# A change to a kernel

A Trainium2 kernel in raw Bass. Each change is traced through the code before it is run; then its result is given, and at the end why.

## The inputs

From the reference program:

~~~python
D_MODEL = 1024
BATCH = 1
SEQ = 1024
DEPTH = 1
DEC_BATCH = 8
DEC_SEQ = 4
PAST_LEN = 4096
PAGE_SIZE = 128
EPS = 1e-6
M_HEADS = 4
M_HD = 128
M_DIM = M_HEADS * M_HD
M_CONV = 4
M_CHUNK = 64
N_HEADS = 8
N_KV = 2
N_HPG = N_HEADS // N_KV
N_HD = 64
N_DIM = N_HEADS * N_HD
CMP_BLK = 32
SEL_BLK = 64
TOPK = 16
WINDOW = 512
SEL_QBLK = 64
WIN_QBLK = 128
FORCE_SCORE = 1e4
NB = 32
MAX_DIST = 1024
MEM_LEN = 256
X_HEADS = 4
X_HD = D_MODEL // X_HEADS
D_FF = 2816
F_CONV = 3
IN_SIZES = (M_DIM, M_DIM, M_HEADS, M_HEADS, M_DIM, N_DIM, 2 * N_KV * N_HD, 2 * N_KV * N_HD, 2 * N_KV * N_HD, 3 * N_HEADS, D_MODEL, D_MODEL)
IN_DIM = 3 * M_DIM + 2 * M_HEADS + N_DIM + 6 * N_KV * N_HD + 3 * N_HEADS + 2 * D_MODEL
kernel_name = 'hybrid_mlstm_nsa_decoder_step'
~~~

The reference program's inputs, by name, type and shape:

~~~text
x_prompt: float32 [1, 1024, 1024]
x_sample: float32 [8, 4, 1024]
mem_prompt: float32 [1, 256, 1024]
cache_nsa_kv: float32 [1, 320, 128, 4, 2, 64]
cache_win_kv: float32 [1, 8, 512, 2, 2, 64]
state_mlstm_C: float32 [1, 8, 4, 128, 128]
state_mlstm_n: float32 [1, 8, 4, 128]
state_mlstm_m: float32 [1, 8, 4]
state_mlstm_conv: float32 [1, 8, 3, 512]
state_ffn_conv: float32 [1, 8, 2, 2816]
cache_mem_kv: float32 [1, 8, 256, 2, 4, 256]
page_table: int32 [8, 32]
rel_bias: float32 [32, 8]
norms: float32 [1, 6, 1024]
w_in: float32 [1, 1024, 4896]
m_gate_b: float32 [1, 2, 4]
m_conv_w: float32 [1, 4, 512]
m_conv_b: float32 [1, 512]
m_wq: float32 [1, 4, 128, 128]
m_wk: float32 [1, 4, 128, 128]
m_norm: float32 [1, 4, 128]
cmp_w1: float32 [1, 2, 2048, 64]
cmp_w2: float32 [1, 2, 64, 64]
cmp_pe: float32 [1, 2, 32, 64]
w_up_m: float32 [1, 512, 1024]
w_up_n: float32 [1, 512, 1024]
w_out: float32 [1, 1024, 1024]
x_wq: float32 [1, 1024, 1024]
x_wkv: float32 [1, 1024, 2048]
x_wo: float32 [1, 1024, 1024]
f_wu: float32 [1, 1024, 2816]
f_wg: float32 [1, 1024, 2816]
f_wd: float32 [1, 2816, 1024]
f_conv_w: float32 [1, 3, 2816]
f_conv_b: float32 [1, 2816]
~~~

## The kernel

This version passes the check below. Parts that the changes do not touch are left out, as marked.

~~~python
from contextlib import ExitStack, contextmanager
import concourse.bass as bass
import numpy as np
from concourse import mybir
F32 = mybir.dt.float32
I32 = mybir.dt.int32
F32R = mybir.dt.float32r
ACT = mybir.ActivationFunctionType
ALU = mybir.AluOpType
AX = mybir.AxisListType
ds = bass.ds
P = 128
D = 1024
KD = D // P
TP = 1024
NTILE = TP // P
NSEQ, TS = 8, 4
NS = NSEQ * TS
T = TP + NS
# ... lines 20 to 23 left out
NH, HD = 8, 64
# ... lines 25 to 28 left out
WIN = 512
PAST, PAGE = 4096, 128
NPAGE = PAST // PAGE
NBUCKET, MAX_DIST = 32, 1024
MEM = 256
# ... lines 34 to 41 left out
Q_XM, Q_QN, Q_KCMP, Q_VCMP, Q_KSEL, Q_KWIN = 0, 4, 8, 9, 10, 11
# ... lines 43 to 60 left out
    def __init__(self, eng, sem, base=0):
        self.eng, self.sem, self.base, self.n = eng, sem, base, 0
    def link(self, ins):
        self.n += 1
        ins.then_inc(self.sem, 1)
        self.eng.wait_ge(self.sem, self.base + self.n)
# ... lines 67 to 73 left out
def stage(nc, name):
    with ExitStack() as outer:
        used = []
        def sem(n):
            used.append(outer.enter_context(nc.semaphore(f"{name}_{n}")))
# ... lines 79 to 84 left out
def rms_norm(nc, name, K, src, gain, out, sq, rstd, ss, load=None, clear=None):
# ... lines 86 to 88 left out
        loaded = [sem(f"loaded{c}") for c in range(KD)]
# ... lines 90 to 125 left out
def residual_norm(nc, name, K, src, gains, g, x, h, sq, rstd, ss, store=None, high=None, low=None, keep=None):
    with stage(nc, name) as (ctx, sem):
        sq_ready, sq_used, rstd_ready, mean_ready, root_ready, scaled, summed, out_ready, stored = map(
# ... lines 129 to 356 left out
        sb = lambda n, s: ctx.enter_context(nc.sbuf_tensor(n, s, F32))
# ... lines 358 to 360 left out
        loaded, staged, steps, conv_ready, stored, act_done = map(
            sem, ("loaded", "staged", "steps", "conv_ready", "stored", "act_done"))
# ... lines 363 to 400 left out
def gates(nc, A, K, tokm, tokn, sm, psum):
    lf, b, a, g, tmp = sm["lf"], sm["b"], sm["a"], sm["g"], sm["tmp"]
    n = NTILE + 1
    with stage(nc, "gates") as (ctx, sem):
        gb = ctx.enter_context(nc.sbuf_tensor("gb", [P, 8], F32))
        loaded, steps, act_steps, cum_ready, og_done = map(sem, ("loaded", "steps", "act_steps", "cum_ready", "og_done"))
# ... lines 407 to 446 left out
def mlstm(nc, A, O, K, hm, tokm, sm, psum):
    with stage(nc, "mlstm") as (ctx, sem):
        sb = lambda n, s: ctx.enter_context(nc.sbuf_tensor(n, s, F32))
# ... lines 450 to 466 left out
        S = {n: sem(n) for n in names}
# ... lines 468 to 483 left out
        def _(act):
            act.wait_ge(S["loaded"], 32)
            with act.Fori(0, NTILE) as i:
# ... lines 487 to 494 left out
                for h in range(MH):
                    nc.scalar.activation(dec[:, h, :], dec[:, h, :], ACT.Exp,
                                         bias=ac[:, h:h + 1]
# ... lines 498 to 528 left out
                nc.tensor.matmul(psum[:, 7, 0:2 * MH], K["last"][:, :], Mb[:, :], start=True, stop=True
                                 ).then_inc(S["last_ready"], 1)
# ... lines 531 to 539 left out
                    last = nc.tensor.transpose(psum[:, 4, h * P:(h + 1) * P], num[:, h, 0:MD], K["ident"][:, :])
# ... lines 541 to 543 left out
                last = nc.tensor.transpose(psum[:, 4, h * P:(h + 1) * P], C[:, h, 0:MD], K["ident"][:, :])
# ... lines 545 to 561 left out
                nc.vector.tensor_tensor(tmp[:, :, :], per_all(K["ident"][:, :]), per_head(a, P), ALU.mult
                                        ).then_inc(S["diag_a_ready"], 1)
# ... lines 564 to 570 left out
                nc.vector.tensor_tensor(tmp[:, :, :], per_all(K["ident"][:, :]), per_head(M[:, :], P), ALU.mult
                                        ).then_inc(S["diag_m_ready"], 1)
# ... lines 573 to 616 left out
def mlstm_sample(nc, A, O, K, hm, tokm, sm, psum):
    with stage(nc, "smlstm") as (ctx, sem):
        sb = lambda n, s: ctx.enter_context(nc.sbuf_tensor("sm_" + n, s, F32))
# ... lines 620 to 639 left out
        S = {n: sem(n) for n in names}
        block = ctx.enter_context(nc.Block())
        last = NTILE
        a, b = sm["a"][0:NS, last, :], sm["b"][0:NS, last, :]
        ones, ident = K["ones"], K["ident"]
# ... lines 645 to 817 left out
NCMP = TP // CB
RAWW = 1920
STRIPW, CSTRIPW, WSTRIPW = TP, NCMP + 4 * (NTILE - 1), WIN + P
def compress_setup(nc, A, K, N, zn, psum):
    with stage(nc, "cmp") as (ctx, sem):
        sb = lambda n, s: ctx.enter_context(nc.sbuf_tensor("cmp_" + n, s, F32))
        pe_in = sb("pe", [P, 2, CB])
        act_out = sb("act", [P, 2, NCMP])
        rel, onehot, rmask, rv = sb("rel", [NBUCKET, NH]), sb("onehot", [NBUCKET, 2048]), sb("rmask", [NH, 2048]), sb("rv", [NH, 2048])
        loaded, layer1_ready, bias_ready, act_ready, layer2_ready, copied, vec_ready, vec_masked, stored = map(sem, (
# ... lines 828 to 830 left out
        def _(sp):
            for dst, src in ((N["w1"][:, :, :, :], A["cmp_w1"]), (N["w2"][:, :, :], A["cmp_w2"]), (pe_in[:, :, :], A["cmp_pe"]),
                             (rel[:, :], A["rel"]), (onehot[:, :], A["onehot"]), (rmask[:, :], A["rmask"])):
                sp.dma_start(dst, src).then_inc(loaded, 16)
            sp.wait_ge(vec_masked, 4)
            sp.dma_start(A["bias_vec"], rv[:, :]).then_inc(stored, 16)
            sp.wait_ge(stored, 16)
        @block.tensor
        def _(pe):
# ... lines 840 to 850 left out
            last.then_inc(layer1_ready, 1)
            pe.wait_ge(act_ready, 2)
# ... lines 853 to 856 left out
        def _(ve):
            ve.wait_ge(loaded, 96)
            for q in range(4):
                ve.wait_ge(vec_ready, q + 1)
                c = slice(q * 512, (q + 1) * 512)
                nc.vector.tensor_tensor(rv[:, c], psum[0:NH, q, :], rmask[:, c], ALU.add).then_inc(vec_masked, 1)
            ve.wait_ge(layer1_ready, 1)
            nc.vector.tensor_copy(N["pb"][:, :], psum[:, 4:6, 0]).then_inc(bias_ready, 1)
# ... lines 865 to 868 left out
        def _(act):
            act.wait_ge(bias_ready, 1)
            for kv in range(2):
                nc.scalar.activation(act_out[:, kv, :], psum[:, 6 + kv, 0:NCMP], ACT.Gelu_apprx_tanh,
                                     bias=N["pb"][:, kv:kv + 1]).then_inc(act_ready, 1)
def nsa_prompt(nc, A, K, N, zn, tokn, gates, on, psum):
    units = [(br, t, g) for t in range(NTILE) for br in BRANCHES for g in range(HEADS_AT_ONCE)]
    U = len(units)
    PER_TILE = len(BRANCHES) * HEADS_AT_ONCE
    NBUF = 4
    def keys(u):
        br, t, _ = units[u]
        if br == CMP:
            return 0, NCMP
        first = 0 if br == SEL else max(0, t - WIN // P)
        return first, (t + 1 - first) * P
    turns = []
    for u in range(U):
        nt = -(-keys(u)[1] // P)
        turns += [(u, k, min(4, nt - k)) for k in range(0, nt, 4)]
    by_unit = [[q for q, x in enumerate(turns) if x[0] == u] for u in range(U)]
    NT = len(turns)
    with stage(nc, "nsap") as (ctx, sem):
        sb = lambda n, s: ctx.enter_context(nc.sbuf_tensor("np_" + n, s, F32))
        raw = sb("raw", [P, 2, RAWW])
        strip, wstrip, cstrip = sb("strip", [P, 2, STRIPW]), sb("wstrip", [P, 2, WSTRIPW]), sb("cstrip", [P, 2, CSTRIPW])
# ... lines 895 to 905 stand in the diff
        def _(sp):
            for p in range(NPAIR):
                if p:
                    sp.wait_ge(S["flipped"], p)
                for g in range(2):
                    h = p + NPAIR * g
                    src = A["bias_vec"][h:h + 1, 0:RAWW]
                    src = bass.AP(tensor=src.tensor, offset=src.offset, ap=[[1, P], [1, RAWW]])
                    sp.dma_start(raw[:, g, :], src).then_inc(S["raw_loaded"], 16)
        @block.tensor
        def _(pe):
            def scores(i, u):
                br, t, g = units[u]
                k0, nk = keys(u)
                if u >= 2:
                    pe.wait_ge(S["logits_ready"], i * U + u - 1)
                hs = slice(g * HD, (g + 1) * HD)
                src = {CMP: N["kcmp"], SEL: zn[:, Q_KSEL - 4, :], SLIDE: zn[:, Q_KWIN - 4, :]}[br]
                for c in range(0, nk, 512):
                    w = min(512, nk - c)
                    last = nc.tensor.matmul(psum[:, 2 * (u % 2) + c // 512, 0:w], qs[hs, t * P:(t + 1) * P],
# ... lines 927 to 934 stand in the diff
                    if q >= 2:
# ... lines 936 to 944 stand in the diff
                k0, nk = keys(u)
                pe.wait_ge(S["copied"], i * NT + by_unit[u][-1] + 1)
                if t >= 2 and br == BRANCHES[0]:
                    pe.wait_ge(S["on_stored"], i * NTILE + t + 1)
                nt = -(-nk // P)
                for j in range(nt):
                    if br == CMP:
                        v = N["vcmp"][0:NCMP, g * HD:(g + 1) * HD]
                    else:
                        c = (N_VSEL if br == SEL else N_VWIN) + g * HD
# ... lines 955 to 958 left out
                last.then_inc(S["pv_ready"], 1)
            with pe.Fori(0, NPAIR) as i:
                pe.wait_ge(S["on_stored"], i * NTILE + 2)
# ... lines 962 to 980 left out
        def _(act):
            def exp(i, u):
                x = pb[:, u % NBUF, 0:keys(u)[1]]
                act.wait_ge(S["max_ready"], i * U + u + 1)
                if u >= NBUF:
                    act.wait_ge(S["inverted"], i * U + u - NBUF + 1)
                nc.scalar.activation(x, x, ACT.Exp, bias=nm[:, u % NBUF:u % NBUF + 1],
                                     accum_out=sums[:, u % NBUF:u % NBUF + 1]).then_inc(S["exp_ready"], 1)
            def copies(i, u):
                if u >= 2:
                    act.wait_ge(S["pv_ready"], i * U + u - 1)
                w = min(P, keys(u)[1])
                for q in by_unit[u]:
                    _, k, n = turns[q]
                    act.wait_ge(S["turn_ready"], i * NT + q + 1)
                    nc.scalar.activation(pt[0:w, u % 2, k:k + n, :], psum[0:w, 4 + q % 2, 0:n * P].rearrange("p (n q) -> p n q", n=n),
                                         ACT.Copy).then_inc(S["copied"], 1)
# ... lines 998 to 1007 left out
        def _(ve):
            def logits(i, u):
                br, t, g = units[u]
                k0, nk = keys(u)
                if br == CMP:
                    bias = cstrip[:, g, 4 * (NTILE - 1 - t):4 * (NTILE - 1 - t) + nk]
                elif br == SEL or t < WIN // P:
                    bias = strip[:, g, (NTILE - 1 - t) * P:TP]
                else:
                    bias = wstrip[:, g, :]
                ve.wait_ge(S["scores_ready"], i * U + u + 1)
                if u >= NBUF:
                    ve.wait_ge(S["turn_ready"], i * NT + by_unit[u - NBUF][-1] + 1)
                x = pb[:, u % NBUF, 0:nk]
                s = psum[:, 2 * (u % 2):2 * (u % 2) + 2, :].rearrange("p a b -> p (a b)")[:, 0:nk]
                nc.vector.tensor_tensor(x, s, bias, ALU.add).then_inc(S["logits_ready"], 1)
                ve.wait_ge(S["logits_ready"], i * U + u + 1)
                nc.vector.tensor_reduce(nm[:, u % NBUF:u % NBUF + 1], x, AX.X, ALU.max, negate=True).then_inc(S["max_ready"], 1)
            def factors(i, u):
                br, t, g = units[u]
                r = rs[:, u % NBUF:u % NBUF + 1]
# ... lines 1029 to 1038 stand in the diff
                                        psum[:, 6 + t % 2, 0:P], 1.0, None, ALU.mult).then_inc(S["on_stored"], 1)
            ve.sem_inc(S["on_stored"], 2)
            with ve.Fori(0, NPAIR) as i:
                nc.vector.tensor_scalar(qs[:, :], zn[:, ds(i, 1), 0:TP].rearrange("p a t -> p (a t)"), CMP_SCALE, None, ALU.mult)
                ch = Chain(ve, S["gates_ready"], 4 * i)
                for g in range(2):
                    ch.link(nc.vector.tensor_copy(gp[:, g, :, :], gates[:, 0:NTILE, ds(3 * (i + NPAIR * g), 3)]))
                for g in range(2):
                    ch.link(nc.vector.tensor_tensor(gp[:, g, 0, CMP:CMP + 1], gp[:, g, 0, CMP:CMP + 1], K["seen"][:, :], ALU.mult))
# ... lines 1048 to 1052 left out
                    nc.vector.tensor_tensor(wstrip[:, g, 0:P], full[:, TP - WSTRIPW:TP - WIN], K["wmask"][:, :], ALU.add)
# ... lines 1054 to 1060 left out
                for u in range(U):
                    if u + 3 < U:
                        logits(i, u + 3)
                    if u + 2 < U:
# ... lines 1065 to 1067 left out
def compress_sample(nc, A, K, N, pages, psum):
    with stage(nc, "cmps") as (ctx, sem):
        sb = lambda n, s: ctx.enter_context(nc.sbuf_tensor("cs_" + n, s, F32))
        kv_in = sb("kv", [P, 2, NPAGE, 2 * PAGE])
        act_out = sb("act", [P, 2, P])
        loaded = [sem("loaded0"), sem("loaded1")]
        loaded_soft = [N["soft"][n] for n in ("c0", "c1")]
# ... lines 1075 to 1086 stand in the diff
                    eng.dma_start(kv_in[:, j, ds(at[e], 1), :].rearrange("p a x -> p (a x)"),
                                  A["pool"][ds(page[e], 1), :, 0:2 * PAGE].rearrange("a p x -> (a p) x")).then_inc(done[j], 16)
# ... lines 1089 to 1111 stand in the diff
                            last = nc.tensor.matmul(psum[:, kv, 0:NB], N["w1"][:, kv, r, :],
                                                    kv_in[:, j, :, kv * PAGE + r:(kv + 1) * PAGE:CB],
                                                    start=(r == 0), stop=(r == CB - 1))
                    last.then_inc(layer1_ready, 1)
                    pe.wait_ge(act_ready, 4 * i + 2 * j + 2)
                    nc.tensor.matmul(psum[:, 2, 0:NB], N["w2"][:, 0, :], act_out[:, 0, :], start=True, stop=True)
                    nc.tensor.matmul(psum[:, 3, 0:P], act_out[:, 1, :], N["w2"][:, 1, :], start=True, stop=True
# ... lines 1119 to 1130 stand in the diff
            with ve.Fori(0, NSEQ // 2) as i:
                for j in range(2):
                    ve.wait_ge(layer2_ready, 2 * i + j + 1)
                    nc.vector.tensor_scalar(N["kc"][:, ds(2 * i + j, 1), :].rearrange("p a x -> p (a x)"), psum[:, 2, 0:NB],
                                            1.0, None, ALU.mult)
                    nc.vector.tensor_scalar(N["vc"][:, ds(2 * i + j, 1), :].rearrange("p a x -> p (a x)"), psum[:, 3, 0:P],
                                            1.0, None, ALU.mult).then_inc(copied, 1)
CMPC, TAILC = 1024, 1152
BW = TAILC + NS
def nsa_sample(nc, A, O, K, N, zn, tokn, gates, pages, on, psum):
    with stage(nc, "nsas") as (ctx, sem):
        sb = lambda n, s: ctx.enter_context(nc.sbuf_tensor("ns_" + n, s, F32))
        qf, qz = sb("qf", [P, 2, P]), sb("qz", [P, NSEQ, P])
        relq, onehot, delta = sb("relq", [P, NH]), sb("onehot", [P, BW]), sb("delta", [P, TS])
        relr = sb("relr", [P, 4, NH, TS])
# ... lines 1146 to 1151 stand in the diff
        ws = sb("ws", [P, WIN + NS])
        pc, pcg = sb("pc", [P, P]), sb("pcg", [P, P])
# ... lines 1154 to 1160 stand in the diff
        S = {n: sem(n) for n in names}
        S.update(N["soft"])
        block = ctx.enter_context(nc.Block())
        CMPJ, WINJ, WTAIL, IMP, SEL0, STAIL = 0, 1, 2, 3, 4, 12
# ... lines 1165 to 1212 stand in the diff
            pe.wait_ge(S["rel_ready"], 1)
            for n, c in enumerate(range(0, BW, 512)):
# ... lines 1215 to 1220 stand in the diff
                def job(n):
                    n += s * NJ
                    if n >= 2:
                        pe.wait_ge(S["score_drained"], n - 1)
                    return psum[:, n % 2, :]
                def per_sequence(n, rhs, w):
# ... lines 1227 to 1229 left out
                    last.then_inc(S["score_ready"], 1)
                per_sequence(CMPJ, lambda b: N["kc"][:, 4 * s + b, :], P)
                pe.wait_ge(S[f"win_loaded{s}"], 64)
                per_sequence(WINJ, lambda b: win[:, b, 0, :], WIN)
                nc.tensor.matmul(job(WTAIL)[:, 0:NS], qf[:, s, :], zn[:, Q_KWIN - 4, TP:T], start=True, stop=True
                                 ).then_inc(S["score_ready"], 1)
                out = job(IMP)
# ... lines 1237 to 1244 stand in the diff
                def turn(n, src, w, k):
                    n += s * NT
                    if n >= 2:
                        pe.wait_ge(S["turn_copied"], n - 1)
                    for j in range(k):
                        last = nc.tensor.transpose(psum[0:w, 2 + n % 2, j * P:(j + 1) * P], src[:, j * w:(j + 1) * w], K["ident"][:, :])
                    last.then_inc(S["turn_ready"], 1)
                def products(n, w, k, value):
                    first, last_job = n == TC, n == TST
                    n += s * NT
                    pe.wait_ge(S["turn_copied"], n + 1)
                    if first:
                        pe.wait_ge(S["out_copied"], s + 1)
                    for j in range(k):
                        for b in range(4):
                            last = nc.tensor.matmul(psum[:, 4 + b, 0:32], value(b, j), pt[0:w, n % 2, j, b * 32:(b + 1) * 32],
                                                    start=first and j == 0, stop=last_job and j == k - 1)
                    last.then_inc(S["pv_ready"], 1)
                pe.wait_ge(S["probs_ready"], 3 * s + 1)
                turn(TC, pcg[:, :], P, 1)
                products(TC, P, 1, lambda b, j: N["vc"][:, 4 * s + b, :])
# ... lines 1266 to 1269 left out
                products(TWT, NS, 1, lambda b, j: tokn[0:NS, NTILE, N_VWIN:N_VWIN + P])
                pe.wait_ge(S["probs_ready"], 3 * s + 3)
                turn(TS0, ss[:, 0:4 * P], P, 4)
# ... lines 1273 to 1280 stand in the diff
        @block.scalar
        def _(act):
            for s in range(2):
                def exp(k, x):
                    act.wait_ge(S["max_ready"], 3 * s + k + 1)
                    nc.scalar.activation(x, x, ACT.Exp, bias=nm[:, k:k + 1], accum_out=sums[:, k:k + 1]).then_inc(S["exp_ready"], 1)
                def gate(k, dst, x):
                    act.wait_ge(S["scale_ready"], 3 * s + k + 1)
                    act.wait_ge(S["exp_ready"], 3 * s + k + 1)
                    nc.scalar.activation(dst, x, ACT.Copy, scale=rs[:, k:k + 1]).then_inc(S["probs_ready"], 1)
                def copy(n, w, k):
                    n += s * NT
                    act.wait_ge(S["turn_ready"], n + 1)
                    if n >= 2:
                        act.wait_ge(S["pv_ready"], n - 1)
                    nc.scalar.activation(pt[0:w, n % 2, 0:k, :], psum[0:w, 2 + n % 2, 0:k * P].rearrange("p (k r) -> p k r", k=k),
                                         ACT.Copy).then_inc(S["turn_copied"], 1)
# ... lines 1298 to 1316 stand in the diff
            nc.vector.tensor_copy(relr[:, 1:4, :, :].rearrange("p b h q -> p b (h q)"),
                                  relr[:, 0, :, :].rearrange("p h q -> p (h q)").unsqueeze(1).to_broadcast([P, 3, NH * TS])
                                  ).then_inc(S["rel_ready"], 1)
# ... lines 1320 to 1332 left out
                last = nc.vector.tensor_copy(qz[:, q, c], qf[:, q // 4, c])
            last.then_inc(S["q_ready"], 1)
            ve.wait_ge(S["bias_ready"], 1)
# ... lines 1336 to 1344 stand in the diff
                    ve.wait_ge(S["score_ready"], n + 1)
                    return psum[:, n % 2, :]
                def most(k, x):
                    nc.vector.tensor_reduce(nm[:, k:k + 1], x, AX.X, ALU.max, negate=True).then_inc(S["max_ready"], 1)
                def scale(k, g):
                    ve.wait_ge(S["exp_ready"], 3 * s + k + 1)
                    ch.link(nc.vector.reciprocal(rs[:, k:k + 1], sums[:, k:k + 1]))
                    if k == 0:
                        ch.link(nc.vector.tensor_scalar(pc[:, :], pc[:, :], rs[:, 0:1], None, ALU.mult))
                        nc.vector.tensor_copy(rs[:, 0:1], gr[:, s, 0:1]).then_inc(S["scale_ready"], 1)
                    else:
                        nc.vector.tensor_tensor(rs[:, k:k + 1], rs[:, k:k + 1], gr[:, s, g:g + 1], ALU.mult).then_inc(S["scale_ready"], 1)
                def drained(ins, n):
                    ins.then_inc(S["score_drained"], 1)
                    ve.wait_ge(S["score_drained"], s * NJ + n + 1)
                if s:
                    ve.wait_ge(S["turn_ready"], NT)
                x = job(CMPJ)
                drained(nc.vector.tensor_tensor(pc[:, :], x[:, 0:P], bias[:, CMPC:CMPC + P], ALU.add), CMPJ)
                most(0, pc[:, :])
                x = job(WINJ)
                drained(nc.vector.tensor_tensor(ws[:, 0:WIN], x, bias[:, WIN:2 * WIN], ALU.add), WINJ)
                ch.link(nc.vector.tensor_tensor(ws[:, 0:TS], ws[:, 0:TS], wmask[:, :], ALU.add))
                x = job(WTAIL)
                drained(nc.vector.tensor_tensor(ws[:, WIN:WIN + NS], x[:, 0:NS], bias[:, TAILC:BW], ALU.add), WTAIL)
# ... lines 1370 to 1374 left out
                drained(nc.vector.tensor_reduce(imp[:, 0:NBLK], x[:, 0:P].rearrange("p (b c) -> p b c", c=SB // CB), AX.X, ALU.add), IMP)
# ... lines 1376 to 1380 left out
                for c in range(8):
# ... lines 1382 to 1385 left out
                    if c < 6:
                        drained(nc.vector.scalar_tensor_tensor(out=out, in0=x3, scalar=bias[:, 0:1], in1=mask,
                                                               op0=ALU.add, op1=ALU.add), SEL0 + c)
                    else:
                        drained(nc.vector.tensor_tensor(ss[:, c * 512:(c + 1) * 512], x, bias[:, (c - 6) * 512:(c - 5) * 512],
# ... lines 1391 to 1393 left out
                drained(nc.vector.tensor_tensor(ss[:, PAST:PAST + NS], x[:, 0:NS], bias[:, TAILC:BW], ALU.add), STAIL)
# ... lines 1395 to 1398 left out
                ve.wait_ge(S["pv_ready"], (s + 1) * NT)
# ... lines 1400 to 1406 left out
def merge(nc, A, h, high, low, hm, on, dst, acc):
    GATE, BRANCH = KD * P, 4 * P
    with stage(nc, "merge") as (ctx, sem):
        sb = lambda n, s: ctx.enter_context(nc.sbuf_tensor("mg_" + n, s, F32))
# ... lines 1411 to 1420 left out
        def weights(i, r):
            at = r * (GATE + BRANCH)
# ... lines 1423 to 1425 left out
        def _(sp):
            for r in range(2):
                for dst_w, src, done in zip((gate_w, branch_w), weights(0, r), (gate_loaded, branch_loaded)):
                    sp.dma_start(dst_w[:, r, :], src).then_inc(done[r], 16)
# ... lines 1430 to 1465 left out
        def _(act):
            for g in range(NG):
                c = slice(g * GW, (g + 1) * GW)
                act.dma_start(h[:, :, c], A["h_spill"][:, :, c]).then_inc(h_loaded[g], 16)
# ... lines 1470 to 1508 left out
def cross_prompt(nc, O, K, qx, mk, mv, ox, psum):
    with stage(nc, "xp") as (ctx, sem):
        sb = lambda n, s: ctx.enter_context(nc.sbuf_tensor("xp_" + n, s, F32))
# ... lines 1512 to 1516 left out
        S = {n: sem(n) for n in names}
# ... lines 1518 to 1525 left out
        def _(pe):
            def scores(i, h):
# ... lines 1528 to 1530 left out
                last.then_inc(S["score_ready"], 1)
            with pe.Fori(0, NTILE) as i:
                pe.wait_ge(S["q_ready"], i + 1)
                scores(i, 0)
                for h in range(XH):
                    if h + 1 < XH:
                        if h >= 1:
                            pe.wait_ge(S["exp_ready"], XH * i + h)
# ... lines 1539 to 1541 left out
                        last = nc.tensor.transpose(psum[:, 2 + h % 2, m * P:(m + 1) * P], p[:, h % 2, m * P:(m + 1) * P], K["ident"][:, :])
                    last.then_inc(S["turn_ready"], 1)
# ... lines 1544 to 1548 left out
                    last.then_inc(S["pv_ready"], 1)
        @block.scalar
        def _(act):
            with act.Fori(0, NTILE) as i:
                for h in range(XH):
                    act.wait_ge(S["max_ready"], XH * i + h + 1)
                    nc.scalar.activation(p[:, h % 2, :], psum[:, h % 2, 0:MEM], ACT.Exp, bias=nm[:, h % 2:h % 2 + 1],
                                         accum_out=sums[:, h % 2:h % 2 + 1]).then_inc(S["exp_ready"], 1)
                    act.wait_ge(S["turn_ready"], XH * i + h + 1)
# ... lines 1558 to 1560 left out
        def _(ve):
            with ve.Fori(0, NTILE) as i:
                nc.vector.tensor_scalar(q[:, :, :], qx[:, :, ds(i * P, P)], float(D // XH) ** -0.5, None, ALU.mult
                                        ).then_inc(S["q_ready"], 1)
                def most(h):
                    ve.wait_ge(S["score_ready"], XH * i + h + 1)
# ... lines 1567 to 1569 left out
                for h in range(XH):
                    s = sums[:, h % 2:h % 2 + 1]
                    ve.wait_ge(S["exp_ready"], XH * i + h + 1)
# ... lines 1573 to 1577 left out
                    ve.wait_ge(S["pv_ready"], XH * i + h + 1)
# ... lines 1579 to 1582 left out
def cross_sample(nc, A, K, qx, ox, psum):
    with stage(nc, "xs") as (ctx, sem):
        sb = lambda n, s: ctx.enter_context(nc.sbuf_tensor("xs_" + n, s, F32))
        qz = sb("qz", [P, NSEQ, KD, P])
        kv = sb("kv", [P, 2, KD * MEM])
        p, pt = sb("p", [P, MEM]), sb("pt", [P, 2, P])
        nm, sums = sb("nm", [P, 1]), sb("sums", [P, 1])
        cleared, q_ready, k_used, score_ready, max_ready, exp_ready, inverted, probs_ready, turn_ready, turn_copied, v_used = map(sem, (
            "cleared", "q_ready", "k_used", "score_ready", "max_ready", "exp_ready", "inverted", "probs_ready", "turn_ready",
            "turn_copied", "v_used"))
        loaded = [sem("loaded0"), sem("loaded1")]
# ... lines 1594 to 1596 left out
        def _(sp):
            for n in range(2 * NSEQ):
                if n >= 2:
                    used, at = (k_used, n - 1) if n - 2 < NSEQ else (v_used, n - 1 - NSEQ)
                    sp.wait_ge(used, at)
                src = A["mem_k"][n] if n < NSEQ else A["mem_v"][n - NSEQ]
                sp.dma_start(kv[:, n % 2, :], src).then_inc(loaded[n % 2], 16)
# ... lines 1604 to 1607 left out
        def _(ve):
# ... lines 1609 to 1616 left out
            nc.vector.tensor_reduce(nm[:, :], psum[:, 0, 0:MEM], AX.X, ALU.max, negate=True).then_inc(max_ready, 1)
            ve.wait_ge(exp_ready, 1)
# ... lines 1619 to 1640 left out
                last = nc.tensor.transpose(psum[:, 1, m * P:(m + 1) * P], p[:, m * P:(m + 1) * P], K["ident"][:, :])
# ... lines 1642 to 1653 left out
def ffn(nc, A, O, high, low, mid, ring, acc):
    with stage(nc, "ffn") as (ctx, sem):
        sb = lambda n, s: ctx.enter_context(nc.sbuf_tensor("ff_" + n, s, F32))
# ... lines 1657 to 1665 left out
        S = {n: sem(n) for n in names}
        block = ctx.enter_context(nc.Block())
        @block.sync
        def _(sp):
# ... lines 1670 to 1673 left out
            with sp.Fori(1, KF) as i:
                sp.wait_ge(S["wu_split"], i)
                sp.dma_start(ring[:, 0, :], A["f_wu"][ds(i, 1), :, :].rearrange("a p k -> p (a k)")).then_inc(S["wu_loaded"], 16)
                sp.wait_ge(S["wg_split"], i)
                sp.dma_start(ring[:, 1, :], A["f_wg"][ds(i, 1), :, :].rearrange("a p k -> p (a k)")).then_inc(S["wg_loaded"], 16)
# ... lines 1679 to 1701 left out
        def _(act):
            act.sem_inc(S["u_copied"], 1)
            with act.Fori(0, KF) as i:
# ... lines 1705 to 1709 left out
                nc.scalar.activation(cv[:, :], cv[:, :], ACT.Gelu_apprx_tanh).then_inc(S["gelu_ready"], 1)
# ... lines 1711 to 1750 left out
def build(nc, A, O):
    with ExitStack() as ctx:
        K, place = {}, {}
        def sb(name, shape, c=ctx):
            t = c.enter_context(nc.sbuf_tensor(name, shape, F32))
            place[name] = nc.sbuf_base - 4 * int(np.prod(shape[1:]))
            return t
        def over(name, at, shape):
            return nc.alloc_sbuf_tensor_at(name, shape, F32R, offset=place[at])
        psum = ctx.enter_context(nc.psum_tensor("psum", [P, 8, 512], F32))
# ... lines 1761 to 1765 left out
        pages = ctx.enter_context(nc.sbuf_tensor("pages", [1, NSEQ * NPAGE], I32))
# ... lines 1767 to 1775 left out
        with stage(nc, "load") as (c, sem):
            loaded = sem("loaded")
            block = c.enter_context(nc.Block())
            @block.sync
            def _(sp):
                sp.dma_start(consts[:, :], A["consts"]).then_inc(loaded, 16)
                sp.dma_start(gains[:, :, :], A["gains"]).then_inc(loaded, 16)
                sp.dma_start(pages[:, :], A["page_table"]).then_inc(loaded, 16)
# ... lines 1784 to 1806 left out
        with ExitStack() as c:
            N = {"kcmp": sb("kcmp", [P, NCMP], c), "vcmp": sb("vcmp", [NCMP, P], c),
                 "kc": sb("kc", [P, NSEQ, P], c), "vc": sb("vc", [P, NSEQ, P], c), "n_pool": A["pool"].shape[0],
                 "soft": {n: ctx.enter_context(nc.semaphore(n)) for n in ("c0", "c1", "k_soft0", "k_soft1", "v_soft0", "v_soft1")}}
# ... lines 1811 to 1824 left out
        def norms(name, g, src, store=None, high=None, keep=None, x=x):
# ... lines 1826 to 1886 left out
def lay_out(v):
    L = {}
# ... lines 1889 to 1893 left out
    at, parts = 0, []
# ... lines 1895 to 1933 left out
    qd = np.arange(P) // NBUCKET
    near = PAST + qd[:, None] - (PAST - 1024 + np.arange(1024))[None, :]
    blocks = PAST + qd[:, None] - (np.arange(P) * CB + CB - 1)[None, :]
    tail = qd[:, None] - (np.arange(NS) % TS)[None, :]
    dist = np.concatenate([near, blocks, tail], axis=1)
    L["onehot_s"] = (bias_buckets(dist) == (np.arange(P) % NBUCKET)[:, None]).astype(np.float32)
    L["delta"] = (qd[:, None] == np.arange(TS)[None, :]).astype(np.float32)
    row = np.arange(P)
    rb, rg, rq = row // 32, row // 16 % 2, row % TS
# ... lines 1943 to 1948 stand in the diff
    um, un = chunked(v["w_up_m"][0]), chunked(v["w_up_n"][0][pair])
    L["w_merge"] = np.concatenate([ca, um, cb, un], axis=2)
    L["w_out"] = chunked(v["w_out"][0])
# ... lines 1952 to 1960 left out
    L["f_state"] = np.ascontiguousarray(v["state_ffn_conv"][0].reshape(NSEQ, 2, KF, P).transpose(3, 2, 0, 1))
    L["s_C0"] = np.ascontiguousarray(v["state_mlstm_C"][0].transpose(3, 0, 1, 2))
    L["s_n0"] = v["state_mlstm_n"][0]
# ... lines 1964 to 1970 stand in the diff
def kernel(**inputs):
    import concourse.bacc as bacc
    from concourse.bass_utils import run_bass_kernel_spmd
    v = {n: np.asarray(a) for n, a in inputs.items()}
    nc = bacc.Bacc("TRN2", target_bir_lowering=False, num_devices=1)
    L = lay_out(v)
    A = {n: nc.dram_tensor("in_" + n, a.shape, mybir.dt.from_np(a.dtype), kind="ExternalInput").ap() for n, a in L.items()}
    for n, s in SCRATCH.items():
        A[n] = nc.dram_tensor(n, s, F32, kind="Internal").ap()
    O = {n: nc.dram_tensor("out_" + n, s, F32, kind="ExternalOutput").ap() for n, s in OUTS.items()}
# ... lines 1981 to 2001 left out
~~~

## The check

Each version is built for the chip and then run in the instruction-level simulator with its race detector on. The run must end, and the outputs must be finite and agree with the reference within bounds. A version can fail by a data race, a semaphore race, a deadlock, NaN or inf, wrong values, a read of memory that it has not written, or a refusal by the build. The simulator fills memory that was never written with NaN and refuses most reads of bytes that still belong to an earlier tile.

## Change 1, to the kernel above

~~~diff
--- before.py
+++ after.py
@@ -895,11 +895,10 @@
         qs = sb("qs", [P, TP])
         pb = sb("p", [P, NBUF, TP])
         pt = sb("pt", [P, 2, NTILE, P])
-        diag = sb("diag", [P, 2, P])
         gp = sb("gp", [P, 2, NTILE, 3])
         nm, sums, rs = sb("nm", [P, NBUF]), sb("sums", [P, NBUF]), sb("rs", [P, NBUF])
         names = ("raw_loaded", "flipped", "setup_ready", "scores_ready", "logits_ready", "max_ready", "exp_ready", "inverted",
-                 "diag_ready", "turn_ready", "copied", "pv_ready", "on_stored", "gates_ready")
+                 "scaled", "turn_ready", "copied", "pv_ready", "on_stored", "gates_ready")
         S = {n: sem(n) for n in names}
         block = ctx.enter_context(nc.Block())
         @block.sync
@@ -927,8 +926,7 @@
                                             src[hs, k0 * P + c:k0 * P + c + w], start=True, stop=True)
                 last.then_inc(S["scores_ready"], 1)
             def turn(i, u):
-                pe.wait_ge(S["exp_ready"], i * U + u + 1)
-                pe.wait_ge(S["diag_ready"], i * U + u + 1)
+                pe.wait_ge(S["scaled"], i * U + u + 1)
                 nk = keys(u)[1]
                 for q in by_unit[u]:
                     _, k, n = turns[q]
@@ -936,9 +934,8 @@
                         pe.wait_ge(S["copied"], i * NT + q - 1)
                     for j in range(n):
                         w = min(P, nk - (k + j) * P)
-                        last = nc.tensor.matmul(psum[0:w, 4 + q % 2, j * P:(j + 1) * P],
-                                                pb[:, u % NBUF, (k + j) * P:(k + j) * P + w], diag[:, u % 2, :],
-                                                start=True, stop=True)
+                        last = nc.tensor.transpose(psum[0:w, 4 + q % 2, j * P:(j + 1) * P],
+                                                   pb[:, u % NBUF, (k + j) * P:(k + j) * P + w], K["ident"][:, :])
                     last.then_inc(S["turn_ready"], 1)
             def values(i, u):
                 br, t, g = units[u]
@@ -1029,10 +1026,8 @@
                 ve.wait_ge(S["exp_ready"], i * U + u + 1)
                 nc.vector.reciprocal(r, sums[:, u % NBUF:u % NBUF + 1]).then_inc(S["inverted"], 1)
                 ve.wait_ge(S["inverted"], i * U + u + 1)
-                if u >= 2:
-                    ve.wait_ge(S["turn_ready"], i * NT + by_unit[u - 2][-1] + 1)
-                nc.vector.tensor_scalar(diag[:, u % 2, :], K["ident"][:, :], r, gp[:, g, t, br:br + 1], ALU.mult, ALU.mult
-                                        ).then_inc(S["diag_ready"], 1)
+                x = pb[:, u % NBUF, 0:keys(u)[1]]
+                nc.vector.tensor_scalar(x, x, r, gp[:, g, t, br:br + 1], ALU.mult, ALU.mult).then_inc(S["scaled"], 1)
             def store(i, t):
                 ve.wait_ge(S["pv_ready"], i * U + (t + 1) * PER_TILE)
                 nc.vector.tensor_scalar(on[:, ds(i, 1), t * P:(t + 1) * P].rearrange("p a t -> p (a t)"),
@@ -1075,12 +1070,11 @@
         layer1_ready, act_ready, layer2_ready, copied = map(sem, ("layer1_ready", "act_ready", "layer2_ready", "copied"))
         block = ctx.enter_context(nc.Block())
         NB = PAST // CB
-        def load(eng, first, step, i, j, done):
-            n = NPAGE // step // 4
-            with eng.Fori(0, n) as p:
+        def load(eng, first, count, i, j, done):
+            with eng.Fori(0, count // 4) as p:
                 if i is not None:
                     eng.wait_ge(layer1_ready, 2 * i + j - 1)
-                at = [(p * 4 + e) * step + first for e in range(4)]
+                at = [p * 4 + e + first for e in range(4)]
                 base = ((2 * i if i is not None else 0) + j) * NPAGE
                 page = [eng.value_load(pages[0:1, ds(base + a, 1)], min_val=0, max_val=N["n_pool"] - 1) for a in at]
                 for e in range(4):
@@ -1089,23 +1083,23 @@
         @block.sync
         def _(sp):
             for j in range(2):
-                load(sp, 0, 2, None, j, loaded)
+                load(sp, 0, 12, None, j, loaded)
             with sp.Fori(1, NSEQ // 2) as i:
                 for j in range(2):
-                    load(sp, 0, 2, i, j, loaded)
+                    load(sp, 0, 12, i, j, loaded)
         @block.gpsimd
         def _(pool):
             for j in range(2):
-                load(pool, 1, 2, None, j, loaded_soft)
+                load(pool, 20, 12, None, j, loaded_soft)
             with pool.Fori(1, NSEQ // 2) as i:
                 for j in range(2):
-                    load(pool, 1, 2, i, j, loaded_soft)
+                    load(pool, 20, 12, i, j, loaded_soft)
         @block.tensor
         def _(pe):
             with pe.Fori(0, NSEQ // 2) as i:
                 for j in range(2):
-                    pe.wait_ge(loaded[j], 8 * NPAGE * i + 8 * NPAGE)
-                    pe.wait_ge(loaded_soft[j], 8 * NPAGE * i + 8 * NPAGE)
+                    pe.wait_ge(loaded[j], 16 * 20 * i + 16 * 20)
+                    pe.wait_ge(loaded_soft[j], 16 * 12 * i + 16 * 12)
                     pe.wait_ge(copied, 2 * i + j + 1)
                     for kv in range(2):
                         for r in range(CB):
@@ -1119,12 +1113,19 @@
                                      ).then_inc(layer2_ready, 1)
         @block.scalar
         def _(act):
-            with act.Fori(0, NSEQ // 2) as i:
+            def gelu(i, j):
+                act.wait_ge(layer1_ready, 2 * i + j + 1)
+                for kv in range(2):
+                    nc.scalar.activation(act_out[:, kv, :], psum[:, kv, 0:NB], ACT.Gelu_apprx_tanh,
+                                         bias=N["pb"][:, kv:kv + 1]).then_inc(act_ready, 1)
+            for j in range(2):
+                load(act, 12, 8, None, j, loaded)
+            with act.Fori(0, NSEQ // 2 - 1) as i:
                 for j in range(2):
-                    act.wait_ge(layer1_ready, 2 * i + j + 1)
-                    for kv in range(2):
-                        nc.scalar.activation(act_out[:, kv, :], psum[:, kv, 0:NB], ACT.Gelu_apprx_tanh,
-                                             bias=N["pb"][:, kv:kv + 1]).then_inc(act_ready, 1)
+                    gelu(i, j)
+                    load(act, 12, 8, i + 1, j, loaded)
+            for j in range(2):
+                gelu(NSEQ // 2 - 1, j)
         @block.vector
         def _(ve):
             ve.sem_inc(copied, 1)
@@ -1146,6 +1147,8 @@
         bias = sb("bias", [P, BW])
         group, tmask, wmask = sb("group", [P, P]), sb("tmask", [P, 2, NS]), sb("wmask", [P, TS])
         gr = sb("gr", [P, 2, 3])
+        row_token, row_head = sb("row_token", [NS, 2, P]), sb("row_head", [P, 3 * NH])
+        picked = sb("picked", [P, 2, 3 * NH])
         kbuf, vbuf = sb("kbuf", [P, 2, 4, 4 * PAGE]), sb("vbuf", [P, 2, 4, 4 * PAGE])
         win = sb("win", [P, 4, 2, WIN])
         ss = sb("ss", [P, PAST + NS])
@@ -1154,7 +1157,7 @@
         imp, top, bmask = sb("imp", [P, SB + 1]), sb("top", [P, 16]), sb("bmask", [P, SB + 1])
         nm, sums, rs = sb("nm", [P, 3]), sb("sums", [P, 3]), sb("rs", [P, 3])
         pt = sb("pt", [P, 2, 4, P])
-        names = ("loaded", "win_loaded0", "win_loaded1", "gates_stored", "gates_loaded", "k_loaded0", "k_loaded1", "v_loaded0", "v_loaded1",
+        names = ("loaded", "win_loaded0", "win_loaded1", "k_loaded0", "k_loaded1", "v_loaded0", "v_loaded1",
                  "q_ready", "rel_ready", "bias_ready", "bias_copied", "score_ready", "score_drained", "pc_ready", "max_ready",
                  "exp_ready", "scale_ready", "probs_ready", "turn_ready", "turn_copied", "pv_ready", "out_copied", "steps",
                  "kept", "gpass")
@@ -1165,48 +1168,52 @@
         NJ = 13
         TC, TW, TWT, TS0, TST, NT = 0, 1, 2, 3, 11, 12
         NBLK = PAST // SB
-        def load_pages(eng, s, sequences, kind):
-            def load(buf, at, done, j, c):
-                for b in sequences:
-                    n = (4 * s + b) * NPAGE
-                    page = [eng.value_load(pages[0:1, ds(4 * c + n + p, 1)], min_val=0, max_val=N["n_pool"] - 1) for p in range(4)]
-                    for p in range(4):
-                        eng.dma_start(buf[:, j, b, p * PAGE:(p + 1) * PAGE],
-                                      A["pool"][ds(page[p], 1), :, at:at + PAGE].rearrange("a p x -> (a p) x")).then_inc(done[j], 16)
-            kd, vd = (S[f"k_{kind}0"], S[f"k_{kind}1"]), (S[f"v_{kind}0"], S[f"v_{kind}1"])
+        def load(eng, kind, s, c, j, mine):
+            buf, at = (kbuf, 2 * PAGE) if kind[0] == "k" else (vbuf, 3 * PAGE)
+            for first in range(0, len(mine), 4):
+                some = mine[first:first + 4]
+                page = [eng.value_load(pages[0:1, ds(4 * c + (4 * s + b) * NPAGE + p, 1)], min_val=0, max_val=N["n_pool"] - 1)
+                        for b, p in some]
+                for (b, p), g in zip(some, page):
+                    eng.dma_start(buf[:, j, b, p * PAGE:(p + 1) * PAGE],
+                                  A["pool"][ds(g, 1), :, at:at + PAGE].rearrange("a p x -> (a p) x")).then_inc(S[kind + str(j)], 16)
+        def first_values(eng, s, mine, name):
+            for c in range(2):
+                if s:
+                    eng.wait_ge(S["pv_ready"], TS0 + 6 + c + 1)
+                load(eng, "v_" + name, s, c, c, mine)
+        def load_pages(eng, s, mine, name):
             with eng.Fori(0, 4) as i:
                 for j in range(2):
                     eng.wait_ge(S["score_ready"], 2 * i + j + s * NJ + SEL0 - 1)
-                    load(kbuf, 2 * PAGE, kd, j, 2 * i + j)
-            with eng.Fori(0, 4) as i:
+                    load(eng, "k_" + name, s, 2 * i + j, j, mine)
+            first_values(eng, s, mine, name)
+            with eng.Fori(1, 4) as i:
                 for j in range(2):
                     eng.wait_ge(S["pv_ready"], 2 * i + j + s * NT + TS0 - 1)
-                    load(vbuf, 3 * PAGE, vd, j, 2 * i + j)
+                    load(eng, "v_" + name, s, 2 * i + j, j, mine)
+        sp_pages = [(0, p) for p in range(4)] + [(3, 0), (3, 1)]
+        pool_pages = [(1, p) for p in range(4)] + [(3, 2), (3, 3)]
+        act_pages = [(2, p) for p in range(4)]
         @block.gpsimd
         def _(pool):
             for s in range(2):
-                load_pages(pool, s, (2, 3), "soft")
+                load_pages(pool, s, pool_pages, "soft")
         @block.sync
         def _(sp):
             for dst, src in ((relq[:, :], A["relq"]), (onehot[:, :], A["onehot_s"]), (delta[:, :], A["delta"]),
-                             (group[:, :], A["group"]), (tmask[:, :, :], A["tmask"]), (wmask[:, :], A["wmask_s"])):
+                             (group[:, :], A["group"]), (tmask[:, :, :], A["tmask"]), (wmask[:, :], A["wmask_s"]),
+                             (row_token[:, :, :], A["row_token"]), (row_head[:, :], A["row_head"])):
                 sp.dma_start(dst, src).then_inc(S["loaded"], 16)
-            sp.dma_start(A["gate_rows"], gates[0:NS, NTILE, :]).then_inc(S["gates_stored"], 16)
             sp.dma_start(O["winp"], A["winp"]).then_inc(S["kept"], 16)
             sp.dma_start(O["zkv"], zn[:, 4:8, :]).then_inc(S["kept"], 16)
             sp.dma_start(O["tkv"], tokn[:, :, 0:2 * P]).then_inc(S["kept"], 16)
-            sp.wait_ge(S["gates_stored"], 16)
-            for q in range(NSEQ):
-                src = A["gate_rows"][q * TS:(q + 1) * TS, :].rearrange("q (h r) -> h q r", r=3)
-                for h in range(NH):
-                    r = (q % 4) * 32 + h * TS
-                    sp.dma_start(gr[r:r + TS, q // 4, :], src[h, :, :]).then_inc(S["gates_loaded"], 16)
             for s in range(2):
                 if s:
                     sp.wait_ge(S["pv_ready"], TWT + 1)
                 for b in range(4):
                     sp.dma_start(win[:, b, :, :], A["winp"][4 * s + b]).then_inc(S[f"win_loaded{s}"], 16)
-                load_pages(sp, s, (0, 1), "loaded")
+                load_pages(sp, s, sp_pages, "loaded")
             sp.wait_ge(S["kept"], 48)
         @block.tensor
         def _(pe):
@@ -1215,6 +1222,8 @@
                 w = min(512, BW - c)
                 last = nc.tensor.matmul(psum[:, 5 + n, 0:w], relr[:, :, :, :].rearrange("p b h q -> p (b h q)"),
                                         onehot[:, c:c + w], start=True, stop=True)
+            for s in range(2):
+                last = nc.tensor.matmul(psum[:, 4, s * 32:s * 32 + 3 * NH], row_token[:, s, :], gates[0:NS, NTILE, :], start=True, stop=True)
             last.then_inc(S["bias_ready"], 1)
             pe.wait_ge(S["q_ready"], 1)
             for s in range(2):
@@ -1237,8 +1246,8 @@
                 pe.wait_ge(S["pc_ready"], s + 1)
                 nc.tensor.matmul(out[:, 0:P], group[:, :], pc[:, :], start=True, stop=True).then_inc(S["score_ready"], 1)
                 for c in range(8):
-                    pe.wait_ge(S[f"k_loaded{c % 2}"], 128 * (4 * s + c // 2 + 1))
-                    pe.wait_ge(S[f"k_soft{c % 2}"], 128 * (4 * s + c // 2 + 1))
+                    pe.wait_ge(S[f"k_loaded{c % 2}"], 160 * (4 * s + c // 2 + 1))
+                    pe.wait_ge(S[f"k_soft{c % 2}"], 96 * (4 * s + c // 2 + 1))
                     per_sequence(SEL0 + c, lambda b: kbuf[:, c % 2, b, :], 4 * PAGE)
                 nc.tensor.matmul(job(STAIL)[:, 0:NS], qf[:, s, :], zn[:, Q_KSEL - 4, TP:T], start=True, stop=True
                                  ).then_inc(S["score_ready"], 1)
@@ -1273,8 +1282,8 @@
                 for c in range(8):
                     if c < 7:
                         turn(TS0 + c + 1, ss[:, (c + 1) * 4 * P:(c + 2) * 4 * P], P, 4)
-                    pe.wait_ge(S[f"v_loaded{c % 2}"], 128 * (4 * s + c // 2 + 1))
-                    pe.wait_ge(S[f"v_soft{c % 2}"], 128 * (4 * s + c // 2 + 1))
+                    pe.wait_ge(S[f"v_loaded{c % 2}"], 160 * (4 * s + c // 2 + 1))
+                    pe.wait_ge(S[f"v_soft{c % 2}"], 96 * (4 * s + c // 2 + 1))
                     products(TS0 + c, P, 4, lambda b, j: vbuf[:, c % 2, b, j * P:(j + 1) * P])
                 turn(TST, ss[:, PAST:PAST + NS], NS, 1)
                 products(TST, NS, 1, lambda b, j: tokn[0:NS, NTILE, N_VSEL:N_VSEL + P])
@@ -1298,19 +1307,26 @@
                 exp(0, pc[:, :])
                 exp(1, ws[:, :])
                 gate(0, pcg[:, :], pc[:, :])
+                for c in range(8):
+                    act.wait_ge(S["score_ready"], c + s * NJ + SEL0 - 1)
+                    load(act, "k_loaded", s, c, c % 2, act_pages)
                 gate(1, ws[:, :], ws[:, :])
                 exp(2, ss[:, :])
+                first_values(act, s, act_pages, "loaded")
                 gate(2, ss[:, :], ss[:, :])
                 copy(TC, P, 1)
                 copy(TW, P, 4)
                 copy(TWT, NS, 1)
+                copy(TS0, P, 4)
                 for c in range(8):
-                    copy(TS0 + c, P, 4)
-                copy(TST, NS, 1)
+                    copy(TS0 + c + 1, *((P, 4) if c < 7 else (NS, 1)))
+                    if c < 6:
+                        act.wait_ge(S["pv_ready"], c + 2 + s * NT + TS0 - 1)
+                        load(act, "v_loaded", s, c + 2, c % 2, act_pages)
         @block.vector
         def _(ve):
             ch = Chain(ve, S["steps"])
-            ve.wait_ge(S["loaded"], 96)
+            ve.wait_ge(S["loaded"], 128)
             dst = relr[:, :, :, :].rearrange("p b h q -> p b (h q)")
             ch.link(nc.vector.tensor_copy(relr[:, 0, :, :], relq[:, :].unsqueeze(2).to_broadcast([P, NH, TS])))
             ch.link(nc.vector.tensor_tensor(relr[:, 0, :, :], relr[:, 0, :, :], delta[:, :].unsqueeze(1).to_broadcast([P, NH, TS]), ALU.mult))
@@ -1336,9 +1352,11 @@
             for n, c in enumerate(range(0, BW, 512)):
                 w = min(512, BW - c)
                 last = nc.vector.tensor_copy(bias[:, c:c + w], psum[:, 5 + n, 0:w])
+            for s in range(2):
+                ch.link(nc.vector.tensor_tensor(picked[:, s, :], psum[:, 4, s * 32:s * 32 + 3 * NH], row_head[:, :], ALU.mult))
+                last = nc.vector.tensor_reduce(gr[:, s, :], picked[:, s, :].rearrange("p (h r) -> p r h", r=3), AX.X, ALU.add)
             last.then_inc(S["out_copied"], 1)
             ve.wait_ge(S["out_copied"], 1)
-            ve.wait_ge(S["gates_loaded"], 16 * 64)
             for s in range(2):
                 def job(n):
                     n += s * NJ
@@ -1943,6 +1961,8 @@
     L["group"] = ((rb[:, None] == rb) & (rg[:, None] == rg) & (rq[:, None] == rq)).astype(np.float32)
     tok = np.arange(NS)
     ok = [(tok // TS == 4 * s + rb[:, None]) & (tok % TS <= rq[:, None]) for s in range(2)]
+    L["row_token"] = np.stack([(np.arange(NS)[:, None] == (4 * s + rb[None, :]) * TS + rq[None, :]) for s in range(2)], 1).astype(np.float32)
+    L["row_head"] = (row[:, None] // TS % NH == np.arange(3 * NH)[None, :] // 3).astype(np.float32)
     L["tmask"] = np.where(np.stack(ok, 1), 0.0, NEG).astype(np.float32)
     L["wmask_s"] = np.where(np.arange(TS) <= rq[:, None], NEG, 0.0).astype(np.float32)
     ca, cb = chunked(ga), chunked(gb)
@@ -1964,7 +1984,7 @@
     L["s_n0t"] = np.repeat(v["state_mlstm_n"][0], TS, axis=0)
     L["s_m0t"] = np.repeat(v["state_mlstm_m"][0], TS, axis=0)
     return L
-SCRATCH = {"gate_rows": (NS, 3 * NH), "bias_vec": (NH, 2048), "h_spill": (P, KD, T), "x_spill": (P, KD, T)}
+SCRATCH = {"bias_vec": (NH, 2048), "h_spill": (P, KD, T), "x_spill": (P, KD, T)}
 OUTS = {"y": (P, KD, T), "p_mconv": (P, 4, 3), "s_mconv": (P, 4, NSEQ, 3), "p_C": (P, MH, MD), "p_n": (P, MH),
         "p_m": (1, MH), "s_C": (P, NSEQ, MH, MD), "s_n": (NSEQ, MH, MD), "s_m": (NSEQ, MH), "winp": (NSEQ, P, 2, WIN),
         "mk": (P, KD, MEM), "mv": (P, 2, D), "p_fconv": (P, KF, 2), "s_fconv": (P, KF, NSEQ, 2), "zkv": (P, 4, T), "tkv": (P, NTILE + 1, 2 * P)}
~~~

### Trace

1. Hunks in order.
   - `nsa_prompt` setup: `diag` goes; semaphore `diag_ready` becomes `scaled`.
   - `turn`: waits on `scaled` in place of `exp_ready` and `diag_ready`; the matmul against `diag` becomes a transpose into banks 4 and 5.
   - `factors`: scales `pb[:, u % NBUF]` in place; the wait on `turn_ready` goes.
   - `compress_sample`: pages split 12/8/12 over SP, ACT and Pool; PE counts become 320 and 192; ACT interleaves gelu and loads.
   - `nsa_sample` buffers: adds `row_token`, `row_head`, `picked`; drops `gates_stored` and `gates_loaded`.
   - `nsa_sample` loads: pages split 6/4/6; counts 160 and 96; first V chunks issued apart.
   - `nsa_sample` gates: the DRAM bounce becomes two matmuls into bank 4 plus a masked reduce into `gr`.
   - ACT order changed; `loaded` 96 to 128; two host tables added; `gate_rows` removed.

2. `nsa_prompt`, does PE read `pb` before it is final? `factors` waits `exp_ready >= i*U+u+1`, then `inverted`, then writes `x` and increments `scaled`. `turn` waits `scaled >= i*U+u+1`, so the removed `exp_ready` wait is implied. The reciprocal in `r` is covered by the `inverted` wait.

3. Is a slot rewritten too early? For u=4, `logits` waits `turn_ready >= i*NT + by_unit[0][-1] + 1`, so the transposes of unit 0 have read slot 0. ACT's exp of unit 4 waits for `max_ready` 5, which follows that `logits`. The removed `turn_ready` wait protected `diag` only. On the next pair, u=0..3 have no such wait, but `store` for the last tile waits `pv_ready >= i*U + 8*PER_TILE`, and those products needed every turn copied. Closed.

4. Is the transpose legal and equal? A CMP unit has nk=32: input [128,32], output `psum[0:32, ...]` by 128 columns, identity [128,128]. `turn` in `nsa_sample` transposes the same shape with w=NS=32. A full block gives 128 by 128. The factors r and gate are per query row, which is a partition of `pb`; `diag` applied the same product to the same row. Values agree.

5. `compress_sample` coverage. SP: first 0, p=0..2, pages 0..11. ACT: first 12, p=0..1, pages 12..19. Pool: first 20, pages 20..31. All 32 once. `loaded[j]` gets (12+8)*16=320 per round, `loaded_soft[j]` gets 192; PE waits for exactly those multiples.

6. Can a later round's increments meet an earlier wait? SP for (i,j) waits `layer1_ready >= 2*i+j-1`; at i=1, j=0 that is 1, the layer-1 matmuls of sequence 0, after PE passed its wait for 320. Until then the count cannot pass 320. ACT at loop i=0, j=0 waits for 1 in `gelu`, then in `load(..., i+1, ...)` for 2*1+0-1=1. At i=2, j=1 it waits for 6 and loads sequence 7; the tail handles gelu 6 and 7. The 8 ACT rounds match 8 sequences. Neither slot nor semaphore can be overrun.

7. Deadlock there? PE for sequence 2 needs ACT's load, issued after gelu(0,0), which needs only layer 1 of sequence 0. PE's `act_ready` waits are met by gelus in the same order. No cycle.

8. `nsa_sample` counts. SP has (0,0..3),(3,0),(3,1)=6, ACT (2,0..3)=4, Pool (1,0..3),(3,2),(3,3)=6: 16 distinct pages. 10*16=160 and 6*16=96 per chunk. Each parity has four chunks per s, matching `4*s + c//2 + 1`.

9. K slot reuse. ACT for chunk c waits `score_ready >= c+s*NJ+3`. At c=2, s=0 that is 5: jobs 0..4, so SEL0+0 is finished with slot 0. At c=7 it is 10, so SEL0+5 is done. At s=1, c=0 it is 16, past s=0's job 10. Same bound as the Fori form on SP and Pool.

10. Can ACT parked in K loads starve the others? Before them it does exp 0, exp 1 and gate 0. PE chunks 0..5 need K data and `score_drained`; the printed vector drains of SEL0+c need bias, mask and PSUM. The vector engine's `scale(1)` needs `exp_ready` 3s+2, already given. Gate 1 later feeds PE's turns, which follow all scores. Lines 1370 to 1380 are only partly visible; no printed wait there needs gate 1. No cycle appears.

11. V slots. For s=0 chunks 0 and 1 go to untouched slots. For s=1 `first_values` waits `pv_ready >= 10+c`; chunk 6+c is product index 9+c, finished at 10+c. Exact. SP and Pool then run c=2..7, waiting c+2+12s: at c=2, s=0, 4, product index 3, chunk 0. Exact.

12. ACT in the value phase: after `copy(TS0)`, trip c does `copy(TS0+c+1)`, then waits `pv_ready >= c+4+12s`. Trip 0: copy 4 needs turn 4, which PE issues before the products of index 3; these need `turn_copied` 4 (given by `copy(TS0)`) and V chunk 0. They raise `pv_ready` to 4, and ACT loads chunk 2. Trip 5 waits for 9 and loads chunk 7. Trip 6 copies index 10, trip 7 copies TST=11 with (NS,1), which PE turns after products 10. PE's turn n waits only for copy n-2. No cycle.

13. Gate matmuls. Are operands there? PE waits `rel_ready`, raised by a vector copy after `loaded >= 128`, all eight input DMAs. Shapes: lhsT [32,128], rhs [32,24], output [128,24] at columns 0 and 32 of bank 4. Two starts in one bank clear bits, not data, by the Trainium skill's PSUM page; each group is one matmul, so nothing is lost. Bias uses banks 5, 6 and 7. The definition of `gates` is left out, so its dtype is taken from its use.

14. Who else touches bank 4? Vector reads follow `bias_ready`, carried by the last matmul; PE completes matmuls in order per the TensorE page. Products in banks 4 to 7 first wait `out_copied >= 1`, now on the final reduce. That reduce follows the bias copies and both reads of bank 4, and `ch.link` separates each multiply from its reduce. `ve.wait_ge(S["out_copied"], 1)` covers `gr` and `bias` before their uses.

15. Index check: row 37 has rb=1, h=(37//4)%8=1, rq=1. The old code put token q*4+1 with q=4s+1, head 1 there. `row_token` picks (4s+1)*4+1; `row_head` keeps columns 3..5; the view `p (h r) -> p r h` sums over h and leaves r. Equal. One PSUM input per vector instruction is legal.

16. Space: the sample stage grows by 1024+96+192=1312 bytes per partition; the prompt stage shrinks. The total cannot be formed from printed lines.

17. Weighing: no fault followed. The riskiest new access is ACT's reload of V slots between copies, closed by `act.wait_ge(S["pv_ready"], c + 2 + s * NT + TS0 - 1)`. Residual risk lies in the small space growth and unseen vector lines. A pass is forecast.

Verdict before the run: it passes the check (chance of passing: 84 in 100).

### Result

The version passed the check.

## Why change 1 passed

A near version deadlocked:

~~~text
DeadlockException: Deadlock detected!
simulate(): machine quiescent with 13 timeline(s) still parked — deadlock:
  Core 0: PE waits for ACT, ACT waits for PE.
  The program has branches, so an instruction said to be still to come may never run.
  Core 0: PE is stuck at I-8645 (EventSemaphore, just before kernel.py:1263): nsas_turn_copied (Sem114) is 0 and must be >= 1. ACT I-9860 (Activation, kernel.py:1299) would add 1, but comes 42 instructions after I-9728, where ACT is stuck; 23 more instructions would add to it.
  Core 0: ACT is stuck at I-9728 (TensorLoad, kernel.py:1175): nsas_pv_ready (Sem113) is 0 and must be >= 2. PE I-8649 (Matmult, kernel.py:1263) would add
~~~

From that version to this one:

~~~diff
--- before.py
+++ after.py
@@ -1178,4 +1178,9 @@
                     eng.dma_start(buf[:, j, b, p * PAGE:(p + 1) * PAGE],
                                   A["pool"][ds(g, 1), :, at:at + PAGE].rearrange("a p x -> (a p) x")).then_inc(S[kind + str(j)], 16)
+        def first_values(eng, s, mine, name):
+            for c in range(2):
+                if s:
+                    eng.wait_ge(S["pv_ready"], TS0 + 6 + c + 1)
+                load(eng, "v_" + name, s, c, c, mine)
         def load_pages(eng, s, mine, name):
             with eng.Fori(0, 4) as i:
@@ -1183,5 +1188,6 @@
                     eng.wait_ge(S["score_ready"], 2 * i + j + s * NJ + SEL0 - 1)
                     load(eng, "k_" + name, s, 2 * i + j, j, mine)
-            with eng.Fori(0, 4) as i:
+            first_values(eng, s, mine, name)
+            with eng.Fori(1, 4) as i:
                 for j in range(2):
                     eng.wait_ge(S["pv_ready"], 2 * i + j + s * NT + TS0 - 1)
@@ -1307,7 +1313,5 @@
                 gate(1, ws[:, :], ws[:, :])
                 exp(2, ss[:, :])
-                for c in range(2):
-                    act.wait_ge(S["pv_ready"], c + s * NT + TS0 - 1)
-                    load(act, "v_loaded", s, c, c % 2, act_pages)
+                first_values(act, s, act_pages, "loaded")
                 gate(2, ss[:, :], ss[:, :])
                 copy(TC, P, 1)
~~~

The place that could break is the load of V chunks 0 and 1 on ACT, issued after `exp(2, ss[:, :])` and before `copy(TC, P, 1)`. ACT makes those copies itself. PE's `products` starts with `pe.wait_ge(S["turn_copied"], n + 1)`, so no `pv_ready` of this `s` can arrive before ACT's first copy.

The near version waited there on `act.wait_ge(S["pv_ready"], c + s * NT + TS0 - 1)`: at s=0, c=0 that is 0+0+3-1 = 2. The message shows exactly this pair: ACT needs `nsas_pv_ready` 2 and has 0; PE needs `nsas_turn_copied` 1 and has 0, and the ACT activation that would add it comes 42 instructions after the blocked one.

`first_values` removes the cycle. Under `if s:` nothing is waited for at s=0, when both slots are unused. At s=1 it waits for `TS0 + 6 + c + 1`, which is 10 and 11. These are s=0 products 9 and 10, the last readers of slots 0 and 1. ACT has by then made all 12 copies of s=0, so PE can reach both. The old s=1 wait of 14 had the same flaw (not run).

The rule, from the code and the message: an in-order queue must not wait for a result that needs its own later instruction.

On a chip. No chip run of this version is shown, and a pass in the simulator leaves that open.

The trace in hindsight. The forecast was right. Step 11 carries the decision: untouched slots at s=0, and `pv_ready` 10+c at s=1 as the exact last reader. It proves slot safety but does not test whether ACT, standing before `copy(TC, P, 1)`, can be woken; step 12 traces only the later reloads, and step 17 names those as riskiest. The missing link is that counts 10 and 11 belong to s=0, whose copies ACT has finished. Step 10 rested partly on left-out vector lines, step 13 on the unseen definition of `gates`, and step 16 on a total it could not form; the pass settles these for build and simulator only.

To carry over. When buffer loads guarded by a progress count move onto an engine that also feeds that count, check at each load's position in the queue that the awaited count is reachable from instructions already issued on that engine, including the first fill, which needs no wait.
